# A change to a kernel

A Trainium2 kernel in raw Bass. Each change is traced through the code before it is run; then its result is given, and at the end why.

## The inputs

From the reference program:

~~~python
D_MODEL = 1024
BATCH = 1
SEQ = 512
DEPTH = 1
D_LRU = 1024
LRU_HEADS = 16
LRU_HEAD_DIM = D_LRU // LRU_HEADS
CONV_WIDTH = 4
LRU_C = 8.0
D_POOL = 512
POOL_WINDOWS = (2, 4, 8, 16)
POOL_GROUPS = len(POOL_WINDOWS)
POOL_GROUP_DIM = D_POOL // POOL_GROUPS
D_IN = 2 * D_LRU + D_POOL + 2 * D_MODEL
N_GROUPS = 4
EXPERTS_PER_GROUP = 8
N_EXPERTS = N_GROUPS * EXPERTS_PER_GROUP
TOP_K_EXPERT = 2
D_EXPERT = 512
EXPERT_BLOCK = 256
PLE_DIM = 256
EPS = 1e-6
kernel_name = "hybrid_rglru_pool_hmoe_ple"
_drawn_inputs = setup_inputs
def setup_inputs(seed: int = 0) -> dict:
    key = jax.random.key(seed)
    ks = jax.random.split(key, 32)
    L, D = DEPTH, D_MODEL
    nrm = lambda k, shape, scale: jax.random.normal(k, shape, jnp.float32) * scale
    a_lo, a_hi = 0.9 ** (1.0 / LRU_C), 0.999 ** (1.0 / LRU_C)
    a0 = jax.random.uniform(ks[9], (L, D_LRU), jnp.float32, a_lo, a_hi)
    return {
        "x": nrm(ks[0], (BATCH, SEQ, D), 1.0),
        "p": nrm(ks[1], (DEPTH, BATCH, SEQ, PLE_DIM), 1.0),
        "norm_mix_g": 1.0 + nrm(ks[2], (L, D), 0.05),
        "w_in": nrm(ks[3], (L, D, D_IN), D ** -0.5),
        "conv_w": nrm(ks[4], (L, CONV_WIDTH, D_LRU), CONV_WIDTH ** -0.5),
        "conv_b": nrm(ks[5], (L, D_LRU), 0.02),
        "w_rg": nrm(ks[6], (L, LRU_HEADS, LRU_HEAD_DIM, LRU_HEAD_DIM), LRU_HEAD_DIM ** -0.5),
        "b_rg": nrm(ks[7], (L, D_LRU), 0.02),
        "w_ig": nrm(ks[8], (L, LRU_HEADS, LRU_HEAD_DIM, LRU_HEAD_DIM), LRU_HEAD_DIM ** -0.5),
        "b_ig": nrm(ks[10], (L, D_LRU), 0.02),
        "lru_lambda": jnp.log(a0) - jnp.log1p(-a0),
        "w_pool": nrm(ks[11], (L, POOL_GROUPS, POOL_GROUP_DIM, POOL_GROUP_DIM), POOL_GROUP_DIM ** -0.5),
        "pool_scale": 1.0 + nrm(ks[12], (L, D_POOL), 0.05),
        "w_up_a": nrm(ks[13], (L, D_LRU, D), D_LRU ** -0.5),
        "w_up_b": nrm(ks[14], (L, D_POOL, D), D_POOL ** -0.5),
        "w_out": nrm(ks[15], (L, D, D), D ** -0.5),
        "norm_ffn_g": 1.0 + nrm(ks[16], (L, D), 0.05),
        "w_router_group": nrm(ks[17], (L, D, N_GROUPS), D ** -0.5),
        "b_router_group": nrm(ks[18], (L, N_GROUPS), 0.01),
        "w_router_expert": nrm(ks[19], (L, D, N_EXPERTS), D ** -0.5),
        "b_router_expert": nrm(ks[20], (L, N_EXPERTS), 0.01),
        "w_gate_e": nrm(ks[21], (L, N_EXPERTS, D, D_EXPERT), D ** -0.5),
        "w_up_e": nrm(ks[22], (L, N_EXPERTS, D, D_EXPERT), D ** -0.5),
        "w_down_e": nrm(ks[23], (L, N_EXPERTS, D_EXPERT, D), D_EXPERT ** -0.5),
        "norm_ple_g": 1.0 + nrm(ks[24], (L, D), 0.05),
        "w_ple": nrm(ks[25], (L, PLE_DIM, D), PLE_DIM ** -0.5),
        "w_ple_gate": nrm(ks[26], (L, D, D), D ** -0.5),
        "final_norm_g": 1.0 + nrm(ks[27], (D,), 0.05),
    }
def setup_inputs(seed=0):
    import zlib
    import numpy as np
    out = dict(_drawn_inputs(seed))
    spreads = {}
    factors = {'b_rg': 23.68,
     'b_ig': 17.827,
     'b_router_group': 3.137,
     'b_router_expert': 3.835,
     'norm_ple_g': 6.846}
    for name, (base, spread) in spreads.items():
        noise = np.random.default_rng([zlib.crc32(name.encode()), seed]).standard_normal(out[name].shape)
        drawn = base * np.exp(spread * noise) if base else spread * noise
        out[name] = __import__('jax').numpy.asarray(drawn.astype(out[name].dtype))
    for name, factor in factors.items():
        out[name] = (out[name] * factor).astype(out[name].dtype)
    return out
~~~

## The kernel

This version passes the check below. Parts that the changes do not touch are left out, as marked.

~~~python
from contextlib import ExitStack
import concourse.bass as bass
from concourse import mybir
ALU = mybir.AluOpType
ACT = mybir.ActivationFunctionType
AX = mybir.AxisListType
F32 = mybir.dt.float32
F32R = mybir.dt.float32r
BF16 = mybir.dt.bfloat16
I32 = mybir.dt.int32
U32 = mybir.dt.uint32
P = 128
EPS = 1e-6
LRU_C = 8.0
WINDOWS = (2, 4, 8, 16)
GELU_CUBIC = 0.044715
GELU_SCALE = 1.5957691216057308
SLOTS = 8
SLOT = 4096
C = 64
UNROLL = 8
BIG = 1e30
def build(nc, x, p, norm_mix_g, w_in, conv_w, conv_b, w_rg, b_rg, w_ig, b_ig, lru_lambda, w_pool, pool_scale,
          w_up_a, w_up_b, w_out, norm_ffn_g, w_router_group, b_router_group, w_router_expert, b_router_expert,
          w_gate_e, w_up_e, w_down_e, norm_ple_g, w_ple, w_ple_gate, final_norm_g, out):
    _, S, D = x.shape
    TT = S // P
    KD = D // P
    NX = conv_w.shape[2] // P
    NB = w_up_b.shape[1] // P
    NG = b_router_group.shape[1]
    NE = b_router_expert.shape[1]
    PG = NE // NG
    FE = w_gate_e.shape[3]
    KF = FE // P
    KP = p.shape[3] // P
    NL = NG + NE
    HALF = D // 2
    FAR = 4096
# ... lines 40 to 44 left out
    FIRST_MERGE = 5
    FIRST_OUT = len(blocks) - 2
# ... lines 47 to 49 left out
    for n, (kind, first, _) in enumerate(blocks):
# ... lines 51 to 55 left out
    y_rows = nc.dram_tensor("expert_rows", [2 * S, D], F32, kind="Internal").ap()
    y_halves = y_rows.rearrange("r (h d) -> (r h) d", h=2)
    ctx = ExitStack()
    with ctx:
        def sb(name, shape, dt=F32):
            return ctx.enter_context(nc.sbuf_tensor(name, shape, dt))
        def sem(name):
            return ctx.enter_context(nc.semaphore(name))
        def sb_twin(name, words):
            offset = -(-nc.sbuf_base // 32) * 32
            return sb(name, [P, words]), [
                nc.alloc_sbuf_tensor_at(f"{name}_rounded{w // SLOT}", [P, min(SLOT, words - w)], F32R, offset=offset + 4 * w)
                for w in range(0, words, SLOT)]
        PAD = WINDOWS[-1]
        W = PAD + S
        ring_words, slot_r = sb_twin("ring", SLOTS * SLOT)
        ring = ring_words[:, :].rearrange("p (s w) -> p s w", s=SLOTS)
        r1, (r1_r,) = sb_twin("r1", KD * S)
        r2, (r2_r,) = sb_twin("r2", KD * S)
        r3, (r3_r,) = sb_twin("r3", KD * S)
        r4, (r4_r,) = sb_twin("r4", NB * W)
        gain = sb("gain", [P, D])
        junk = sb("junk", [P, D])
        h1 = r1[:, :].rearrange("p (i d) -> p i d", i=TT)
        xin = r2[:, :].rearrange("p (i d) -> p i d", i=TT)
        ha = r2[:, :].rearrange("p (c t) -> p c t", c=NX)
        u2 = r2[:, :].rearrange("p (i d) -> p i d", i=TT)
# ... lines 83 to 96 left out
        uT_high = r1_r[:, :].rearrange("p (k t) -> p k t", k=KD)
        uT_low = slot_r[0][:, :].rearrange("p (k t) -> p k t", k=KD)
# ... lines 99 to 103 left out
        merged_low = r3_r[:, :].rearrange("p (k t) -> p k t", k=KD)
        def block_half(slot, h):
            return slot.rearrange("p (k f) -> p k f", k=KD)[:, 4 * h:4 * h + 4, :]
        def high_half(n, h):
            return block_half(slot_r[1 + 2 * (n % 2)][:, :], h)
        def whole_half(n, h):
            return block_half(ring[:, 2 + 2 * (n % 2), :], h)
        def low_half(n, h):
            return block_half(slot_r[2 + 2 * (n % 2)][:, :], h)
        def gate_a(j):
            return (junk, gain)[j % 4 // 2][:, (j % 2) * S:(j % 2 + 1) * S]
# ... lines 115 to 117 left out
        def r3_part(n):
            nonlocal o
            o += n
            return r3[:, o - n:o]
# ... lines 122 to 128 left out
        NV = 8 * NX + NB
# ... lines 130 to 136 left out
        before = sb("before", [P, P], BF16)
# ... lines 138 to 144 left out
        rstd = sb("rstd", [P, 4 * TT])
# ... lines 146 to 162 left out
        bank = [ctx.enter_context(nc.psum_tensor(f"bank{b}", [P, 512], F32)) for b in range(8)]
# ... lines 164 to 167 left out
        gain_in = sem("gain_in")
        slot_full = [sem(f"slot_full{s}") for s in range(SLOTS)]
# ... lines 170 to 179 left out
        norm_done = sem("norm_done")
# ... lines 181 to 183 left out
        ut_ready = sem("ut_ready")
# ... lines 185 to 187 left out
        ut_low = sem("ut_low")
# ... lines 189 to 248 left out
        ple_psum = sem("ple_psum")
        ple_ready = sem("ple_ready")
        h2_ready = sem("h2_ready")
        pg_psum = sem("pg_psum")
        pg_sig = sem("pg_sig")
        h3_ready = sem("h3_ready")
        stored = sem("stored")
        def slots_at(m):
            return 16 * (m // SLOTS + 1)
        bank_read = {"xa": conv_done, "xb": xb_copied, "ya": ya_used, "ga": gate_a_ready, "ua": up_a_used,
                     "gb": gate_b_ready, "ub": up_b_used, "out": h1_ready}
        def split_high(act, n, h):
            act.wait_ge(half_in[n % 2][h], 16 * sum(1 for m, g in halves if m <= n and m % 2 == n % 2 and g == h))
            nc.scalar.activation(high_half(n, h), whole_half(n, h), ACT.Copy).then_inc(high_ready, 1)
        def split_low(eng, api, n, h):
            eng.wait_ge(high_ready, halves.index((n, h)) + 1)
            api.tensor_tensor(low_half(n, h), whole_half(n, h), high_half(n, h),
                              ALU.subtract).then_inc(low_ready[low_engine[n, h]], 1)
        def lows_at(n, h):
            at = [x for x in halves if low_engine[x] == low_engine[n, h]]
            return low_ready[low_engine[n, h]], at.index((n, h)) + 1
        def wslot(n, k):
            return ring[:, n % SLOTS, :].rearrange("p (k f) -> p k f", k=k)
        T_PLE = 0
        T_PG = T_PLE + 1
        s0 = T_PLE % SLOTS
        wple = ring[:, s0, 0:KP * D].rearrange("p (k n) -> p k n", k=KP)
        p_rows = ring[:, s0, KP * D:KP * D + TT * KP * P].rearrange("p (i n) -> p i n", i=TT)
        pT = ring[:, s0, KP * D + TT * KP * P:KP * D + 2 * TT * KP * P].rearrange("p (k t) -> p k t", k=KP)
        y_back = ring[:, (s0 + 3) % SLOTS:(s0 + 3) % SLOTS + 2, :].rearrange("p s (i k d) -> p (s i) k d", i=2, k=2)
        ple = ring[:, (s0 + 5) % SLOTS, :].rearrange("p (i d) -> p i d", i=TT)
        u3T = ring[:, (s0 + 6) % SLOTS, :].rearrange("p (k t) -> p k t", k=KD)
        u3 = u2
        fin = ring[:, (s0 + 7) % SLOTS, :].rearrange("p (i d) -> p i d", i=TT)
        psig = r3[:, 0:2 * HALF].rearrange("p (b d) -> p b d", b=2)
        block = ctx.enter_context(nc.Block())
        @block.sync
        def _(sp):
            for i in range(TT):
                sp.dma_start(xin[:, i, :], x[0, i * P:(i + 1) * P, :]).then_inc(x_in[i], 16)
            def dense(w, k0, cols):
                return w[0].rearrange("(k p) n -> p k n", p=P)[:, k0:k0 + 4, cols:cols + 512]
            def small_loads():
# ... lines 292 to 298 left out
                for w, src in enumerate((w_rg, w_ig)):
                    for odd in range(2):
                        sp.dma_start(diag[64 * odd:64 * odd + 64, :, w, 64 * odd:64 * odd + 64],
                                     src[0].rearrange("(c two) i j -> two i c j", two=2)[odd]).then_inc(lru_in, 16)
                sp.dma_start(wpool, w_pool[0].rearrange("g i j -> i g j")).then_inc(lru_in, 16)
                sp.dma_start(wrt[:, :, 0:NG], w_router_group[0].rearrange("(k p) n -> p k n", p=P)).then_inc(lru_in, 16)
                sp.dma_start(wrt[:, :, NG:NL], w_router_expert[0].rearrange("(k p) n -> p k n", p=P)).then_inc(lru_in, 16)
                sp.dma_start(brt[:, 0:NG], b_router_group[0].partition_broadcast(P)).then_inc(lru_in, 16)
                sp.dma_start(brt[:, NG:NL], b_router_expert[0].partition_broadcast(P)).then_inc(lru_in, 16)
            for n, h in halves:
# ... lines 309 to 319 left out
            def load_expert(m, e):
                n, k, w = m, (KD, KD, KF)[m % 3], (w_gate_e, w_up_e, w_down_e)[m % 3]
                src = w[0, e].rearrange("(k p) n -> p k n", p=P) if isinstance(e, int) else \
                    w[0, bass.ds(e, 1)].rearrange("o (k p) n -> p (o k) n", p=P)
                sp.dma_start(wslot(n, k), src).then_inc(slot_full[n % SLOTS], 16)
# ... lines 325 to 333 left out
            with sp.Fori(0, rounds) as r:
                with sp.Fori(0, NE // UNROLL) as g:
# ... lines 336 to 338 left out
                    def wait_expert_read(m):
                        q = m - SLOTS
                        sp.wait_ge((gate_psum, gate_up_psum, y_psum)[q % 3], n0 + (q // 3 + 1))
# ... lines 342 to 348 left out
                    with sp.Else():
                        wait_expert_read(3 * UNROLL)
                        sp.dma_start(wple, w_ple[0].rearrange("(k p) n -> p k n", p=P)).then_inc(slot_full[s0], 16)
                        sp.dma_start(p_rows, p[0, 0].rearrange("(i p) n -> p i n", p=P)).then_inc(slot_full[s0], 16)
                        wg = w_ple_gate[0].rearrange("(k p) n -> p k n", p=P)
                        for h in range(2):
                            wait_expert_read(3 * UNROLL + 1 + h)
                            sp.dma_start(wslot(T_PG + h, KD), wg[:, :, h * HALF:(h + 1) * HALF]).then_inc(
                                slot_full[(T_PG + h) % SLOTS], 16)
            sp.wait_ge(row_free, rounds * NE + 4)
            for i in range(TT):
                for k in range(2):
                    sp.dma_start(y_back[:, i, k, :], y_rows[k * S + i * P:k * S + (i + 1) * P, :]).then_inc(y_in[i], 16)
            for i in range(TT):
                sp.wait_ge(norm_done, 3 * TT + i + 1)
                sp.dma_start(out[0, i * P:(i + 1) * P, :], fin[:, i, :]).then_inc(stored, 16)
            sp.wait_ge(stored, 16 * TT)
        @block.gpsimd
        def _(pool):
            steps = 0
            def after(ins):
                nonlocal steps
                steps += 1
                ins.then_inc(pool_step, 1)
                pool.wait_ge(pool_step, steps)
            nc.gpsimd.memset(eps[:, :], EPS).then_inc(const_ready, 1)
            nc.gpsimd.memset(ident[:, :], 0.0).then_inc(pool_step, 1)
            nc.gpsimd.memset(before[:, :], 1.0).then_inc(pool_step, 1)
            steps = 2
            pool.wait_ge(pool_step, 2)
            nc.gpsimd.affine_select(out=ident[:, :], in_=ident[:, :], compare_op=ALU.not_equal, fill=1.0, base=0,
                                    pattern=[[-1, P]], channel_multiplier=1).then_inc(const_ready, 1)
            nc.gpsimd.memset(diag[:, :, :, :], 0.0).then_inc(zero_ready, 1)
            nc.gpsimd.affine_select(out=before[:, :], in_=before[:, :], compare_op=ALU.is_gt, fill=0.0, base=0,
                                    pattern=[[1, P]], channel_multiplier=-1).then_inc(const_ready, 1)
            nc.gpsimd.memset(ones[:, :], 1.0).then_inc(const_ready, 1)
            nc.gpsimd.iota(iota[:, :], pattern=[[1, C]], base=0, channel_multiplier=0,
                           allow_small_or_imprecise_dtypes=True).then_inc(const_ready, 1)
# ... lines 387 to 396 left out
            def low(n):
                for h in range(2):
                    if low_engine[n, h] == "pool":
                        split_low(pool, nc.gpsimd, n, h)
# ... lines 401 to 420 left out
            low(5)
            pool.wait_ge(rounds_ready, 1)
            rounds = pool.value_load(rounds_i[0:1, 0:1], min_val=1, max_val=S // C)
            pool.sem_inc(row_free, 4)
            last_row = pool.to_reg(4 * S - 1)
            def release_row(n0, m):
                pool.wait_ge(scattered[m % 4], n0 * 4 + 16 * (m // 4 + 1))
                pool.sem_inc(row_free, 1)
            with pool.Fori(0, rounds) as r:
                with pool.Fori(0, NE // UNROLL) as g:
                    n0 = pool.snap((r * (NE // UNROLL) + g) * UNROLL)
                    for m in range(UNROLL):
                        pool.wait_ge(y_stored, n0 + (m + 2))
                        pool.sem_inc(rows_taken, 1)
                        nc.gpsimd.indirect_dma_start(
# ... lines 436 to 439 left out
                            release_row(n0, m - 2)
                    for m in (UNROLL - 2, UNROLL - 1):
                        release_row(n0, m)
        @block.scalar
        def _(act):
            steps = 0
            def after(ins):
                nonlocal steps
                steps += 1
                ins.then_inc(act_chain, 1)
                act.wait_ge(act_chain, steps)
            act.dma_start(gain[:, :], norm_mix_g[0].partition_broadcast(P)).then_inc(gain_in, 16)
            def norm(q, src):
                after(nc.scalar.activation(junk[:, :], src, ACT.Square, accum_out=ssq[:, q:q + 1]))
                nc.scalar.activation(std[:, q:q + 1], ssq[:, q:q + 1], ACT.Sqrt, bias=eps[:, 0:1],
                                     scale=1.0 / D).then_inc(std_done, 1)
            def copy_transposed(q, dst, banks):
                i, h = q // 2, q % 2
                act.wait_ge(ut_psum, q + 1)
                dst_k = dst[:, 4 * h:4 * h + 4, (i % TT) * P:(i % TT + 1) * P]
                nc.scalar.activation(dst_k, bank[banks[q % 4]][:, :].rearrange("p (k t) -> p k t", k=4),
                                     ACT.Copy).then_inc(ut_ready, 1)
            act.wait_ge(const_ready, 1)
            for i in range(TT):
# ... lines 464 to 477 left out
            def conv_tap(c):
                t = position["xa", c]
                act.wait_ge(tile_done, t + 1)
                if c >= 4:
                    act.wait_ge(gates_psum, c - 3)
                    act.wait_ge(scan_done, c - 3)
                nc.scalar.activation(xc[:, c % 4, :], bank[t % 4][:, :], ACT.Identity, bias=col(4, c),
                                     scale=tap(3, c)).then_inc(conv_base, 1)
            def lru_gates(c):
                b = c % 2
                act.wait_ge(gates_psum, c + 1)
                if c >= 2:
                    act.wait_ge(scan_done, c - 1)
                after(nc.scalar.activation(lru_t[:, b, :], bank[4 + 2 * b][:, :], ACT.Sigmoid, bias=col(5, c)))
                nc.scalar.activation(lru_i[:, b, :], bank[5 + 2 * b][:, :], ACT.Sigmoid, bias=col(6, c)).then_inc(i_ready, 1)
                nc.scalar.activation(lru_t[:, b, :], lru_t[:, b, :], ACT.Tanh, scale=decay[:, c:c + 1]).then_inc(tanh_ready, 1)
                act.wait_ge(tanh_ready, c + 1)
                act.wait_ge(sqrt_free, c + 1)
                nc.scalar.activation(lru_t[:, b, :], lru_t[:, b, :], ACT.Sqrt, scale=-4.0).then_inc(sqrt_ready, 1)
            def pool_copy(g):
                t = position["xb", g]
                act.wait_ge(tile_done, t + 1)
                nc.scalar.activation(xbp[:, g, PAD:W], bank[t % 4][:, :], ACT.Copy).then_inc(xb_copied, 1)
            def gelu(c):
                t = position["ya", c]
                b = c % 2
                act.wait_ge(tile_done, t + 1)
                if c >= 2:
                    act.wait_ge(ya_used, c - 1)
                nc.scalar.activation(gel[:, b, :], bank[t % 4][:, :], ACT.Square).then_inc(sq_ready, 1)
                act.wait_ge(garg_ready, c + 1)
                nc.scalar.activation(gel[:, b, :], gel[:, b, :], ACT.Sigmoid, scale=GELU_SCALE).then_inc(gsig_ready, 1)
            def ha_split(c):
                act.wait_ge(ha_ready, c + 1)
                nc.scalar.activation(ha_high[:, c, :], ha[:, c, :], ACT.Copy).then_inc(ha_high_ready, 1)
            def pool_scaled(g):
                act.wait_ge(mixed, g + 1)
                nc.scalar.activation(hb_high[:, g, :], bank[4 + g][:, :], ACT.Copy,
                                     scale=prm[:, 8 * NX + g:8 * NX + g + 1]).then_inc(hb_ready, 1)
            def merge_gate(kind, j):
                t = position[kind, j]
                act.wait_ge(tile_done, t + 1)
                if kind == "gb":
                    nc.scalar.activation(merged[:, j, :], bank[t % 4][:, :], ACT.Sigmoid).then_inc(gate_b_ready, 1)
                else:
                    if j >= 4:
                        act.wait_ge(merged_sum, j - 3)
                    nc.scalar.activation(gate_a(j), bank[t % 4][:, :], ACT.Sigmoid).then_inc(gate_a_ready, 1)
            def merged_split(j):
                act.wait_ge(merged_sum, j + 1)
                nc.scalar.activation(merged_high[:, j, :], merged[:, j, :], ACT.Copy).then_inc(merged_high_ready, 1)
            for t, (kind, c) in enumerate(tiles):
# ... lines 530 to 548 left out
                if t >= 2 and tiles[t - 2][0] == "xa":
                    lru_gates(tiles[t - 2][1])
            act.dma_start(gain[:, :], norm_ffn_g[0].partition_broadcast(P)).then_inc(gain_in, 16)
            for i in range(TT):
                act.wait_ge(h1_ready, TT + i + 1)
# ... lines 554 to 560 left out
            nc.scalar.activation(g4[:, 3, :, :], g4[:, 0, :, :], ACT.Exp).then_inc(gexp_ready, 1)
            act.wait_ge(ediff_ready, 1)
            nc.scalar.activation(t4[:, 7, :], t4[:, 6, :], ACT.Exp).then_inc(eexp_ready, 1)
            act.wait_ge(rounds_ready, 1)
            rounds = act.value_load(rounds_i[0:1, 0:1], min_val=1, max_val=S // C)
            def copy_rows(n):
                act.wait_ge(xrow_psum, n)
                nc.scalar.activation(xrow, bank[0][:, :], ACT.Copy).then_inc(xrow_ready, 1)
            def copy_xT(b, n):
                act.wait_ge(xT_psum, n)
                nc.scalar.activation(xT[:, b, :, :].rearrange("p (h j) c -> p j h c", h=2),
                                     bank[4][:, :].rearrange("p (j h c) -> p j h c", j=4, h=2), ACT.Copy).then_inc(xT_ready, 1)
            copy_rows(1)
            copy_xT(0, 1)
# ... lines 575 to 580 left out
                        nc.scalar.activation(sig, bank[2][:, 0:FE // 2], ACT.Sigmoid).then_inc(sig_ready, 1)
                        copy_rows(n0 + (m + 2))
                        copy_xT(1 - b, n0 + (m + 2))
            for i in range(TT):
                for h in range(2):
                    q = 2 * i + h
                    act.wait_ge(ple_psum, q + 1)
                    nc.scalar.activation(ple[:, i, h * HALF:(h + 1) * HALF], bank[q % 4][:, :], ACT.Copy).then_inc(ple_ready, 1)
            act.dma_start(gain[:, :], norm_ple_g[0].partition_broadcast(P)).then_inc(gain_in, 16)
            for i in range(TT):
                act.wait_ge(h2_ready, i + 1)
                norm(2 * TT + i, h1[:, i, :])
                if i >= 1:
                    copy_transposed(2 * (2 * TT + i - 1), u3T, (4, 5, 6, 7))
                    copy_transposed(2 * (2 * TT + i - 1) + 1, u3T, (4, 5, 6, 7))
            copy_transposed(6 * TT - 2, u3T, (4, 5, 6, 7))
            copy_transposed(6 * TT - 1, u3T, (4, 5, 6, 7))
            act.wait_ge(norm_done, 3 * TT)
            act.dma_start(gain[:, :], final_norm_g.partition_broadcast(P)).then_inc(gain_in, 16)
            for i in range(TT):
                for h in range(2):
                    q = 2 * i + h
                    act.wait_ge(pg_psum, q + 1)
                    if q >= 2:
                        act.wait_ge(h3_ready, q - 1)
                    nc.scalar.activation(psig[:, q % 2, :], bank[q % 4][:, :], ACT.Sigmoid).then_inc(pg_sig, 1)
                act.wait_ge(h3_ready, 2 * i + 2)
                norm(3 * TT + i, h1[:, i, :])
        @block.vector
        def _(dve):
            v = nc.vector
            steps = 0
            def after(ins):
                nonlocal steps
                steps += 1
                ins.then_inc(dve_chain, 1)
                dve.wait_ge(dve_chain, steps)
            def normalise(q, src, dst):
                dve.wait_ge(std_done, q + 1)
                after(v.reciprocal(rstd[:, q:q + 1], std[:, q:q + 1]))
                v.scalar_tensor_tensor(out=dst, in0=src, scalar=rstd[:, q:q + 1], in1=gain[:, :], op0=ALU.mult,
                                       op1=ALU.mult).then_inc(norm_done, 1)
            def uT_split(q):
                i, h = q // 2, q % 2
                dve.wait_ge(ut_ready, q + 1)
                part = slice(4 * h, 4 * h + 4), slice(i * P, (i + 1) * P)
                v.tensor_tensor(uT_low[:, part[0], part[1]], bank[4 + q % 4][:, :].rearrange("p (k t) -> p k t", k=4),
                                uT_high[:, part[0], part[1]], ALU.subtract).then_inc(ut_low, 1)
            dve.wait_ge(gain_in, 16)
            for i in range(TT):
                normalise(i, xin[:, i, :], xin[:, i, :])
# ... lines 632 to 659 left out
            def conv(c):
                t = position["xa", c]
                z, y = bank[t % 4], xc[:, c % 4, :]
                dve.wait_ge(conv_base, c + 1)
                for d in (1, 2, 3):
                    ins = v.scalar_tensor_tensor(out=y[:, d:S], in0=z[:, 0:S - d], scalar=tap(3 - d, c), in1=y[:, d:S],
                                                 op0=ALU.mult, op1=ALU.add)
                    if d < 3:
                        after(ins)
                    else:
                        ins.then_inc(conv_done, 1)
# ... lines 671 to 683 left out
            def gelu(c):
                t, b = position["ya", c], c % 2
                y, w = bank[t % 4], gel[:, b, :]
                dve.wait_ge(sq_ready, c + 1)
                after(v.tensor_scalar(w, w, GELU_CUBIC, 1.0, ALU.mult, ALU.add))
                v.tensor_tensor(w, w, y[:, :], ALU.mult).then_inc(garg_ready, 1)
                dve.wait_ge(gsig_ready, c + 1)
                v.tensor_tensor(w, w, y[:, :], ALU.mult).then_inc(ya_used, 1)
                dve.wait_ge(ya_used, c + 1)
                dve.wait_ge(scan_done, c + 1)
                v.tensor_tensor(ha[:, c, :], ha[:, c, :], w, ALU.mult).then_inc(ha_ready, 1)
            def ha_split(c):
                dve.wait_ge(ha_high_ready, c + 1)
                v.tensor_tensor(ha_low[:, c, :], ha[:, c, :], ha_high[:, c, :], ALU.subtract).then_inc(ha_low_ready, 1)
            def pool_split(g):
                dve.wait_ge(hb_ready, g + 1)
                v.scalar_tensor_tensor(out=hb_low[:, g, :], in0=bank[4 + g][:, :],
                                       scalar=prm[:, 8 * NX + g:8 * NX + g + 1], in1=hb_high[:, g, :], op0=ALU.mult,
                                       op1=ALU.subtract).then_inc(hb_low_ready, 1)
            def merge_up(kind, j):
                t = position[kind, j]
                dve.wait_ge(tile_done, t + 1)
                if kind == "ub":
                    dve.wait_ge(gate_b_ready, j + 1)
                    v.tensor_tensor(merged[:, j, :], merged[:, j, :], bank[t % 4][:, :], ALU.mult).then_inc(up_b_used, 1)
                else:
                    dve.wait_ge(gate_a_ready, j + 1)
                    v.tensor_tensor(gate_a(j), gate_a(j), bank[t % 4][:, :], ALU.mult).then_inc(up_a_used, 1)
                    dve.wait_ge(up_a_used, j + 1)
                    v.tensor_tensor(merged[:, j, :], merged[:, j, :], gate_a(j), ALU.add).then_inc(merged_sum, 1)
            def merged_split(j):
                dve.wait_ge(merged_high_ready, j + 1)
                v.tensor_tensor(merged_low[:, j, :], merged[:, j, :], merged_high[:, j, :],
                                ALU.subtract).then_inc(merged_low_ready, 1)
            def residual(q):
                t, h, i = position["out", q], q // TT, q % TT
                dve.wait_ge(tile_done, t + 1)
                dve.wait_ge(x_back[i], 16)
                res = h1[:, i, h * HALF:(h + 1) * HALF]
                v.tensor_tensor(res, res, bank[t % 4][:, :], ALU.add).then_inc(h1_ready, 1)
# ... lines 724 to 750 left out
            def bc(ap, n):
                return ap.unsqueeze(2).to_broadcast([P, ap.shape[1], n])
            def first_max(scores, n, best, index, cands, onehot):
                after(v.tensor_reduce(best, scores, AX.X, ALU.max))
                after(v.tensor_tensor(cands, scores, bc(best, n), ALU.is_equal))
                after(v.scalar_tensor_tensor(out=cands, in0=cands, scalar=-float(C),
                                             in1=iota[:, 0:n].unsqueeze(1).to_broadcast([P, TT, n]),
                                             op0=ALU.mult, op1=ALU.add))
                after(v.tensor_reduce(index, cands, AX.X, ALU.min))
                after(v.tensor_tensor(onehot, cands, bc(index, n), ALU.is_equal))
# ... lines 761 to 801 left out
            def make_pick(b, e):
                where = place[:, e, :] if isinstance(e, int) else place[:, bass.ds(e, 1), :].rearrange("p o i -> p (o i)")
                v.tensor_tensor(pick[:, b, :, :], iota[:, :].unsqueeze(1).to_broadcast([P, TT, C]), bc(where, C),
                                ALU.is_equal).then_inc(pick_ready, 1)
            def make_info(b, e):
                src = info[:, e, :, :] if isinstance(e, int) else \
                    info[:, bass.ds(e, 1), :, :].rearrange("p o i c -> p (o i) c")
                v.tensor_copy(pinfo[:, b, :, :], src).then_inc(pick_ready, 1)
            def take_info(at):
                v.tensor_scalar(row_i[:, at:at + 1], bank[1][:, 0:1], row_base[:, 0:1], None, ALU.add).then_inc(info_ready, 1)
                v.tensor_copy(gate_c[:, at:at + 1], bank[1][:, 1:2]).then_inc(info_ready, 1)
# ... lines 813 to 843 left out
            dve.wait_ge(pT_psum, 1)
            for k in range(KP):
                v.tensor_copy(pT[:, k, :], bank[4 + k][:, :]).then_inc(pT_ready, 1)
            for i in range(TT):
                dve.wait_ge(y_in[i], 32)
                after(v.tensor_tensor(y_back[:, i, 0, :], y_back[:, i, 0, :], y_back[:, i, 1, :], ALU.add))
                v.tensor_tensor(h1[:, i, :], h1[:, i, :], y_back[:, i, 0, :], ALU.add).then_inc(h2_ready, 1)
            dve.wait_ge(gain_in, 48)
            for i in range(TT):
                normalise(2 * TT + i, h1[:, i, :], u3[:, i, :])
            dve.wait_ge(h2_ready, TT)
            dve.wait_ge(ple_ready, 2 * TT)
            for i in range(TT):
                for h in range(2):
                    q = 2 * i + h
                    cols = slice(h * HALF, (h + 1) * HALF)
                    dve.wait_ge(pg_sig, q + 1)
                    after(v.tensor_tensor(psig[:, q % 2, :], psig[:, q % 2, :], ple[:, i, cols], ALU.mult))
                    v.tensor_tensor(h1[:, i, cols], h1[:, i, cols], psig[:, q % 2, :], ALU.add).then_inc(h3_ready, 1)
                dve.wait_ge(gain_in, 64)
                dve.wait_ge(h3_ready, 2 * i + 2)
                normalise(3 * TT + i, h1[:, i, :], fin[:, i, :])
        @block.tensor
        def _(pe):
            def mm(*a, **k):
                return nc.tensor.matmul(*a, **k)
            pe.wait_ge(const_ready, 2)
            def transpose_rows(q, src, banks):
                i, h = q // 2, q % 2
                if h == 0:
                    pe.wait_ge(norm_done, i + 1)
                if q % (2 * TT) >= 4:
                    pe.wait_ge(ut_low if q < 2 * TT else ut_ready, q - 3)
                for k in range(4):
                    ins = nc.tensor.transpose(bank[banks[q % 4]][:, k * P:(k + 1) * P],
                                              src[:, i % TT, (4 * h + k) * P:(4 * h + k + 1) * P], ident[:, :])
                ins.then_inc(ut_psum, 1)
# ... lines 881 to 883 left out
            nc.tensor.transpose(bank[0][:, 0:NV], vecs[0:NV, :], ident[0:NV, 0:NV]).then_inc(vec_psum, 1)
            pe.wait_ge(ut_low, 2 * TT)
            def lru_gates(c):
                pe.wait_ge(conv_done, c + 1)
                if c >= 2:
                    pe.wait_ge(i_ready, c - 1)
                if c == 0:
                    pe.wait_ge(lru_in, 16 * 9)
                for w in range(2):
                    ins = mm(bank[4 + 2 * (c % 2) + w][:, :], diag[:, c, w, :], xc[:, c % 4, :], start=True, stop=True)
                ins.then_inc(gates_psum, 1)
            def mix(g):
                pe.wait_ge(pooled, g + 1)
                if g % 2 == 0:
                    pe.wait_ge(i_ready, NX - 1 + g // 2)
                mm(bank[4 + g][:, :], wpool[:, g, :], xbp[:, g, PAD:W], start=True, stop=True).then_inc(mixed, 1)
            moving = {"xa": (uT_high, uT_low), "xb": (uT_high, uT_low), "ya": (uT_high, uT_low), "ga": (uT_high, uT_low), "gb": (uT_high, uT_low),
                      "ua": (ha_high, ha_low), "ub": (hb_high, hb_low)}
            for t, (kind, c) in enumerate(tiles):
# ... lines 903 to 927 left out
                    for p_, (still, stream) in enumerate(passes):
                        ins = mm(dst, still, stream, start=(k == 0 and p_ == 0), stop=(k == k_tiles - 1 and p_ == 2))
                ins.then_inc(tile_done, 1)
                if kind == "out" and c > TT:
                    transpose_rows(2 * (c - 1), u2, (4, 5, 6, 7))
                    transpose_rows(2 * (c - 1) + 1, u2, (4, 5, 6, 7))
                if t >= 2 and tiles[t - 2][0] == "xa":
                    lru_gates(tiles[t - 2][1])
                if t // 4 == FIRST_MERGE - 1 and t % 4 >= 2:
                    mix(2 * (t % 4) - 4)
                    mix(2 * (t % 4) - 3)
            pe.wait_ge(h1_ready, 2 * TT)
            def logits(i):
                pe.wait_ge(ut_ready, 2 * (TT + i + 1))
                for k in range(KD):
                    ins = mm(bank[0][:, i * 64:i * 64 + NL], u2T[:, k, i * P:(i + 1) * P], wrt[:, k, :],
                             start=(k == 0), stop=(k == KD - 1))
                return ins
            for i in range(TT - 1):
                logits(i)
            transpose_rows(4 * TT - 2, u2, (4, 5, 6, 7))
            transpose_rows(4 * TT - 1, u2, (4, 5, 6, 7))
            logits(TT - 1).then_inc(logits_psum, 1)
            pe.wait_ge(routed_ready, 1)
            pe.wait_ge(const_ready, 8)
# ... lines 953 to 960 left out
            def gather(b):
                for i in range(TT):
                    for h in range(2):
                        ins = mm(bank[0][h * C:(h + 1) * C, :], pick[:, b, i, :], u2[:, i, h * HALF:(h + 1) * HALF],
                                 start=(i == 0), stop=(i == TT - 1))
                ins.then_inc(xrow_psum, 1)
            def gather_info(b):
                for i in range(TT):
                    for h in range(2):
                        ins = mm(bank[1][h * C:(h + 1) * C, 0:2], pick[:, b, i, :], pinfo[:, b, i, :],
                                 start=(i == 0), stop=(i == TT - 1))
                ins.then_inc(info_psum, 1)
            def transpose_x():
                for j in range(4):
                    ins = nc.tensor.transpose(bank[4][:, j * P:(j + 1) * P], xrow[:, j * P:(j + 1) * P], ident[:, :])
                ins.then_inc(xT_psum, 1)
# ... lines 977 to 1020 left out
            last = pe.snap(rounds * (16 * 3 * NE // SLOTS))
            pe.wait_ge(y_stored, rounds * NE + 1)
            pe.wait_ge(xT_ready, rounds * NE + 1)
            pe.wait_ge(info_ready, rounds * (2 * NE) + 2)
            pe.wait_ge(slot_full[s0], last + slots_at(T_PLE) + 16)
            for i in range(TT):
                for k in range(KP):
# ... lines 1028 to 1030 left out
            for i in range(TT):
                for h in range(2):
                    q = 2 * i + h
                    if q >= 4:
                        pe.wait_ge(ple_ready, q - 3)
                    for k in range(KP):
                        ins = mm(bank[q % 4][:, :], pT[:, k, i * P:(i + 1) * P], wple[:, k, h * HALF:(h + 1) * HALF],
                                 start=(k == 0), stop=(k == KP - 1))
                    ins.then_inc(ple_psum, 1)
            pe.wait_ge(ple_ready, 2 * TT)
            def ple_gate(i):
                pe.wait_ge(ut_ready, 2 * (2 * TT + i + 1))
                for h in range(2):
                    q = 2 * i + h
                    n = T_PG + h
                    if i == 0:
                        pe.wait_ge(slot_full[n % SLOTS], last + slots_at(n))
                    if q >= 4:
                        pe.wait_ge(pg_sig, q - 3)
                    for k in range(KD):
                        ins = mm(bank[q % 4][:, :], u3T[:, k, i * P:(i + 1) * P], wslot(n, KD)[:, k, :],
                                 start=(k == 0), stop=(k == KD - 1))
                    ins.then_inc(pg_psum, 1)
            for i in range(TT):
                transpose_rows(2 * (2 * TT + i), u3, (4, 5, 6, 7))
                transpose_rows(2 * (2 * TT + i) + 1, u3, (4, 5, 6, 7))
                if i >= 1:
                    ple_gate(i - 1)
            ple_gate(TT - 1)
_INS = ["x", "p", "norm_mix_g", "w_in", "conv_w", "conv_b", "w_rg", "b_rg", "w_ig", "b_ig", "lru_lambda", "w_pool",
        "pool_scale", "w_up_a", "w_up_b", "w_out", "norm_ffn_g", "w_router_group", "b_router_group", "w_router_expert",
        "b_router_expert", "w_gate_e", "w_up_e", "w_down_e", "norm_ple_g", "w_ple", "w_ple_gate", "final_norm_g"]
_OUTS = [((1, 512, 1024), "float32")]
def kernel(**inputs):
# ... lines 1065 to 1070 left out
    for name in _INS:
        a = _np.ascontiguousarray(inputs[name])
        arrays[f"in_{name}_dram"] = a
        args.append(nc.dram_tensor(f"in_{name}_dram", a.shape, _mybir.dt.from_np(a.dtype), kind="ExternalInput").ap())
    for i, (shape, dtype) in enumerate(_OUTS):
        dt = _mybir.dt.from_np(_np.dtype(dtype))
        args.append(nc.dram_tensor(f"out_{i}_dram", shape, dt, kind="ExternalOutput").ap())
# ... lines 1078 to 1082 left out
~~~

## The check

Each version is built for the chip and then run in the instruction-level simulator with its race detector on. The run must end, and the outputs must be finite and agree with the reference within bounds. A version can fail by a data race, a semaphore race, a deadlock, NaN or inf, wrong values, a read of memory that it has not written, or a refusal by the build. The simulator fills memory that was never written with NaN and refuses most reads of bytes that still belong to an earlier tile.

## Change 1, to the kernel above

~~~diff
--- before.py
+++ after.py
@@ -249,6 +249,9 @@
         ple_psum = sem("ple_psum")
         ple_ready = sem("ple_ready")
         h2_ready = sem("h2_ready")
+        pg_high_ready = sem("pg_high_ready")
+        pg_low_ready = [sem(f"pg_low_ready{h}") for h in range(2)]
+        final_gain_in = sem("final_gain_in")
         pg_psum = sem("pg_psum")
         pg_sig = sem("pg_sig")
         h3_ready = sem("h3_ready")
@@ -264,6 +267,10 @@
             eng.wait_ge(high_ready, halves.index((n, h)) + 1)
             api.tensor_tensor(low_half(n, h), whole_half(n, h), high_half(n, h),
                               ALU.subtract).then_inc(low_ready[low_engine[n, h]], 1)
+        def gate_low(eng, api, h):
+            eng.wait_ge(pg_high_ready, h + 1)
+            api.tensor_tensor(gate_part("low", h), gate_part("whole", h), gate_part("high", h),
+                              ALU.subtract).then_inc(pg_low_ready[h], 1)
         def lows_at(n, h):
             at = [x for x in halves if low_engine[x] == low_engine[n, h]]
             return low_ready[low_engine[n, h]], at.index((n, h)) + 1
@@ -275,12 +282,16 @@
         wple = ring[:, s0, 0:KP * D].rearrange("p (k n) -> p k n", k=KP)
         p_rows = ring[:, s0, KP * D:KP * D + TT * KP * P].rearrange("p (i n) -> p i n", i=TT)
         pT = ring[:, s0, KP * D + TT * KP * P:KP * D + 2 * TT * KP * P].rearrange("p (k t) -> p k t", k=KP)
-        y_back = ring[:, (s0 + 3) % SLOTS:(s0 + 3) % SLOTS + 2, :].rearrange("p s (i k d) -> p (s i) k d", i=2, k=2)
-        ple = ring[:, (s0 + 5) % SLOTS, :].rearrange("p (i d) -> p i d", i=TT)
-        u3T = ring[:, (s0 + 6) % SLOTS, :].rearrange("p (k t) -> p k t", k=KD)
+        y_back = ring[:, 5:7, :].rearrange("p s (i k d) -> p (s i) k d", i=2, k=2)
+        ple = ring[:, 7, :].rearrange("p (i d) -> p i d", i=TT)
         u3 = u2
-        fin = ring[:, (s0 + 7) % SLOTS, :].rearrange("p (i d) -> p i d", i=TT)
-        psig = r3[:, 0:2 * HALF].rearrange("p (b d) -> p b d", b=2)
+        u3T_high = slot_r[0][:, :].rearrange("p (k t) -> p k t", k=KD)
+        u3T_low = merged_low
+        psig = r4[:, 0:2 * HALF].rearrange("p (b d) -> p b d", b=2)
+        final_gain = r4[:, 2 * HALF:4 * HALF]
+        def gate_part(kind, h):
+            of = {"whole": ring[:, T_PG + h, :], "low": slot_r[T_PG + h][:, :], "high": slot_r[T_PG + 2 + h][:, :]}[kind]
+            return of.rearrange("p (k f) -> p k f", k=KD)
         block = ctx.enter_context(nc.Block())
         @block.sync
         def _(sp):
@@ -359,9 +370,10 @@
             for i in range(TT):
                 for k in range(2):
                     sp.dma_start(y_back[:, i, k, :], y_rows[k * S + i * P:k * S + (i + 1) * P, :]).then_inc(y_in[i], 16)
+            sp.dma_start(final_gain, final_norm_g.partition_broadcast(P)).then_inc(final_gain_in, 16)
             for i in range(TT):
                 sp.wait_ge(norm_done, 3 * TT + i + 1)
-                sp.dma_start(out[0, i * P:(i + 1) * P, :], fin[:, i, :]).then_inc(stored, 16)
+                sp.dma_start(out[0, i * P:(i + 1) * P, :], u3[:, i, :]).then_inc(stored, 16)
             sp.wait_ge(stored, 16 * TT)
         @block.gpsimd
         def _(pool):
@@ -440,6 +452,7 @@
                             release_row(n0, m - 2)
                     for m in (UNROLL - 2, UNROLL - 1):
                         release_row(n0, m)
+            gate_low(pool, nc.gpsimd, 1)
         @block.scalar
         def _(act):
             steps = 0
@@ -561,6 +574,8 @@
             nc.scalar.activation(g4[:, 3, :, :], g4[:, 0, :, :], ACT.Exp).then_inc(gexp_ready, 1)
             act.wait_ge(ediff_ready, 1)
             nc.scalar.activation(t4[:, 7, :], t4[:, 6, :], ACT.Exp).then_inc(eexp_ready, 1)
+            act.wait_ge(norm_done, 2 * TT)
+            act.dma_start(gain[:, :], norm_ple_g[0].partition_broadcast(P)).then_inc(gain_in, 16)
             act.wait_ge(rounds_ready, 1)
             rounds = act.value_load(rounds_i[0:1, 0:1], min_val=1, max_val=S // C)
             def copy_rows(n):
@@ -581,22 +596,27 @@
                         nc.scalar.activation(sig, bank[2][:, 0:FE // 2], ACT.Sigmoid).then_inc(sig_ready, 1)
                         copy_rows(n0 + (m + 2))
                         copy_xT(1 - b, n0 + (m + 2))
-            for i in range(TT):
-                for h in range(2):
-                    q = 2 * i + h
-                    act.wait_ge(ple_psum, q + 1)
-                    nc.scalar.activation(ple[:, i, h * HALF:(h + 1) * HALF], bank[q % 4][:, :], ACT.Copy).then_inc(ple_ready, 1)
-            act.dma_start(gain[:, :], norm_ple_g[0].partition_broadcast(P)).then_inc(gain_in, 16)
+            last = act.snap(rounds * (16 * 3 * NE // SLOTS))
+            for h in range(2):
+                act.wait_ge(slot_full[T_PG + h], last + slots_at(T_PG + h))
+                nc.scalar.activation(gate_part("high", h), gate_part("whole", h), ACT.Copy).then_inc(pg_high_ready, 1)
+            def copy_ple(q):
+                act.wait_ge(ple_psum, q + 1)
+                nc.scalar.activation(ple[:, q // 2, (q % 2) * HALF:(q % 2 + 1) * HALF], bank[q % 4][:, :],
+                                     ACT.Copy).then_inc(ple_ready, 1)
+            for q in range(2 * TT - 2):
+                copy_ple(q)
             for i in range(TT):
                 act.wait_ge(h2_ready, i + 1)
                 norm(2 * TT + i, h1[:, i, :])
-                if i >= 1:
-                    copy_transposed(2 * (2 * TT + i - 1), u3T, (4, 5, 6, 7))
-                    copy_transposed(2 * (2 * TT + i - 1) + 1, u3T, (4, 5, 6, 7))
-            copy_transposed(6 * TT - 2, u3T, (4, 5, 6, 7))
-            copy_transposed(6 * TT - 1, u3T, (4, 5, 6, 7))
-            act.wait_ge(norm_done, 3 * TT)
-            act.dma_start(gain[:, :], final_norm_g.partition_broadcast(P)).then_inc(gain_in, 16)
+                if i == 0:
+                    copy_ple(2 * TT - 2)
+                    copy_ple(2 * TT - 1)
+                else:
+                    copy_transposed(2 * (2 * TT + i - 1), u3T_high, (4, 5, 6, 7))
+                    copy_transposed(2 * (2 * TT + i - 1) + 1, u3T_high, (4, 5, 6, 7))
+            copy_transposed(6 * TT - 2, u3T_high, (4, 5, 6, 7))
+            copy_transposed(6 * TT - 1, u3T_high, (4, 5, 6, 7))
             for i in range(TT):
                 for h in range(2):
                     q = 2 * i + h
@@ -615,17 +635,17 @@
                 steps += 1
                 ins.then_inc(dve_chain, 1)
                 dve.wait_ge(dve_chain, steps)
-            def normalise(q, src, dst):
+            def normalise(q, src, dst, by=gain[:, :]):
                 dve.wait_ge(std_done, q + 1)
                 after(v.reciprocal(rstd[:, q:q + 1], std[:, q:q + 1]))
-                v.scalar_tensor_tensor(out=dst, in0=src, scalar=rstd[:, q:q + 1], in1=gain[:, :], op0=ALU.mult,
+                v.scalar_tensor_tensor(out=dst, in0=src, scalar=rstd[:, q:q + 1], in1=by, op0=ALU.mult,
                                        op1=ALU.mult).then_inc(norm_done, 1)
-            def uT_split(q):
-                i, h = q // 2, q % 2
+            def uT_split(q, high=uT_high, low=uT_low):
+                i, h = q // 2 % TT, q % 2
                 dve.wait_ge(ut_ready, q + 1)
                 part = slice(4 * h, 4 * h + 4), slice(i * P, (i + 1) * P)
-                v.tensor_tensor(uT_low[:, part[0], part[1]], bank[4 + q % 4][:, :].rearrange("p (k t) -> p k t", k=4),
-                                uT_high[:, part[0], part[1]], ALU.subtract).then_inc(ut_low, 1)
+                v.tensor_tensor(low[:, part[0], part[1]], bank[4 + q % 4][:, :].rearrange("p (k t) -> p k t", k=4),
+                                high[:, part[0], part[1]], ALU.subtract).then_inc(ut_low, 1)
             dve.wait_ge(gain_in, 16)
             for i in range(TT):
                 normalise(i, xin[:, i, :], xin[:, i, :])
@@ -844,15 +864,25 @@
             dve.wait_ge(pT_psum, 1)
             for k in range(KP):
                 v.tensor_copy(pT[:, k, :], bank[4 + k][:, :]).then_inc(pT_ready, 1)
-            for i in range(TT):
+            gate_low(dve, v, 0)
+            def add_experts(i):
                 dve.wait_ge(y_in[i], 32)
                 after(v.tensor_tensor(y_back[:, i, 0, :], y_back[:, i, 0, :], y_back[:, i, 1, :], ALU.add))
                 v.tensor_tensor(h1[:, i, :], h1[:, i, :], y_back[:, i, 0, :], ALU.add).then_inc(h2_ready, 1)
+            add_experts(0)
             dve.wait_ge(gain_in, 48)
             for i in range(TT):
+                if i + 1 < TT:
+                    add_experts(i + 1)
                 normalise(2 * TT + i, h1[:, i, :], u3[:, i, :])
+                if i >= 1:
+                    uT_split(2 * (2 * TT + i - 1), u3T_high, u3T_low)
+                    uT_split(2 * (2 * TT + i - 1) + 1, u3T_high, u3T_low)
+            uT_split(6 * TT - 2, u3T_high, u3T_low)
+            uT_split(6 * TT - 1, u3T_high, u3T_low)
             dve.wait_ge(h2_ready, TT)
             dve.wait_ge(ple_ready, 2 * TT)
+            dve.wait_ge(final_gain_in, 16)
             for i in range(TT):
                 for h in range(2):
                     q = 2 * i + h
@@ -860,9 +890,8 @@
                     dve.wait_ge(pg_sig, q + 1)
                     after(v.tensor_tensor(psig[:, q % 2, :], psig[:, q % 2, :], ple[:, i, cols], ALU.mult))
                     v.tensor_tensor(h1[:, i, cols], h1[:, i, cols], psig[:, q % 2, :], ALU.add).then_inc(h3_ready, 1)
-                dve.wait_ge(gain_in, 64)
                 dve.wait_ge(h3_ready, 2 * i + 2)
-                normalise(3 * TT + i, h1[:, i, :], fin[:, i, :])
+                normalise(3 * TT + i, h1[:, i, :], u3[:, i, :], final_gain)
         @block.tensor
         def _(pe):
             def mm(*a, **k):
@@ -873,7 +902,8 @@
                 if h == 0:
                     pe.wait_ge(norm_done, i + 1)
                 if q % (2 * TT) >= 4:
-                    pe.wait_ge(ut_low if q < 2 * TT else ut_ready, q - 3)
+                    norm_ = q // (2 * TT)
+                    pe.wait_ge(*((ut_low, q - 3), (ut_ready, q - 3), (ut_low, q - 2 * TT - 3))[norm_])
                 for k in range(4):
                     ins = nc.tensor.transpose(bank[banks[q % 4]][:, k * P:(k + 1) * P],
                                               src[:, i % TT, (4 * h + k) * P:(4 * h + k + 1) * P], ident[:, :])
@@ -928,9 +958,9 @@
                     for p_, (still, stream) in enumerate(passes):
                         ins = mm(dst, still, stream, start=(k == 0 and p_ == 0), stop=(k == k_tiles - 1 and p_ == 2))
                 ins.then_inc(tile_done, 1)
-                if kind == "out" and c > TT:
-                    transpose_rows(2 * (c - 1), u2, (4, 5, 6, 7))
-                    transpose_rows(2 * (c - 1) + 1, u2, (4, 5, 6, 7))
+                if kind == "out" and c > TT + 1:
+                    transpose_rows(2 * (c - 2), u2, (4, 5, 6, 7))
+                    transpose_rows(2 * (c - 2) + 1, u2, (4, 5, 6, 7))
                 if t >= 2 and tiles[t - 2][0] == "xa":
                     lru_gates(tiles[t - 2][1])
                 if t // 4 == FIRST_MERGE - 1 and t % 4 >= 2:
@@ -943,8 +973,11 @@
                     ins = mm(bank[0][:, i * 64:i * 64 + NL], u2T[:, k, i * P:(i + 1) * P], wrt[:, k, :],
                              start=(k == 0), stop=(k == KD - 1))
                 return ins
-            for i in range(TT - 1):
-                logits(i)
+            logits(0)
+            logits(1)
+            transpose_rows(4 * TT - 4, u2, (4, 5, 6, 7))
+            transpose_rows(4 * TT - 3, u2, (4, 5, 6, 7))
+            logits(2)
             transpose_rows(4 * TT - 2, u2, (4, 5, 6, 7))
             transpose_rows(4 * TT - 1, u2, (4, 5, 6, 7))
             logits(TT - 1).then_inc(logits_psum, 1)
@@ -1038,25 +1071,29 @@
                                  start=(k == 0), stop=(k == KP - 1))
                     ins.then_inc(ple_psum, 1)
             pe.wait_ge(ple_ready, 2 * TT)
-            def ple_gate(i):
-                pe.wait_ge(ut_ready, 2 * (2 * TT + i + 1))
-                for h in range(2):
-                    q = 2 * i + h
-                    n = T_PG + h
-                    if i == 0:
-                        pe.wait_ge(slot_full[n % SLOTS], last + slots_at(n))
-                    if q >= 4:
-                        pe.wait_ge(pg_sig, q - 3)
-                    for k in range(KD):
-                        ins = mm(bank[q % 4][:, :], u3T[:, k, i * P:(i + 1) * P], wslot(n, KD)[:, k, :],
-                                 start=(k == 0), stop=(k == KD - 1))
-                    ins.then_inc(pg_psum, 1)
-            for i in range(TT):
+            def ple_gate(i, h):
+                q = 2 * i + h
+                pe.wait_ge(ut_low, 2 * (TT + i + 1))
+                if i == 0:
+                    pe.wait_ge(pg_low_ready[h], 1)
+                if q >= 4:
+                    pe.wait_ge(pg_sig, q - 3)
+                cols = slice(i * P, (i + 1) * P)
+                for k in range(KD):
+                    wh, wl = gate_part("high", h)[:, k, :], gate_part("low", h)[:, k, :]
+                    for p_, (still, stream) in enumerate(((u3T_high, wh), (u3T_high, wl), (u3T_low, wh))):
+                        ins = mm(bank[q % 4][:, :], still[:, k, cols], stream, start=(k == 0 and p_ == 0),
+                                 stop=(k == KD - 1 and p_ == 2))
+                ins.then_inc(pg_psum, 1)
+            for i in range(TT):
+                if i >= 1:
+                    ple_gate(i - 1, 0)
                 transpose_rows(2 * (2 * TT + i), u3, (4, 5, 6, 7))
                 transpose_rows(2 * (2 * TT + i) + 1, u3, (4, 5, 6, 7))
                 if i >= 1:
-                    ple_gate(i - 1)
-            ple_gate(TT - 1)
+                    ple_gate(i - 1, 1)
+            ple_gate(TT - 1, 0)
+            ple_gate(TT - 1, 1)
 _INS = ["x", "p", "norm_mix_g", "w_in", "conv_w", "conv_b", "w_rg", "b_rg", "w_ig", "b_ig", "lru_lambda", "w_pool",
         "pool_scale", "w_up_a", "w_up_b", "w_out", "norm_ffn_g", "w_router_group", "b_router_group", "w_router_expert",
         "b_router_expert", "w_gate_e", "w_up_e", "w_down_e", "norm_ple_g", "w_ple", "w_ple_gate", "final_norm_g"]
~~~

### Trace

1. Diff, in order (S=512, TT=4, KD=8, SLOTS=8, s0=0, T_PG=1).
 - New semaphores `pg_high_ready`, `pg_low_ready[0..1]`, `final_gain_in`.
 - `gate_low`: low = whole − high, for half h of the gate weight.
 - Views: `y_back` moves to slots 5, 6 and `ple` to 7; `u3T_high` is slot 0, `u3T_low` is r3, `psig` and `final_gain` are in r4. Gate whole/low use slots 1, 2; high uses 3, 4. `fin` is gone.
 - sync: DMA of `final_gain`; stores read `u3`.
 - gpsimd: `gate_low(..., 1)` after its loops.
 - scalar: the norm_ple gain loads before the experts; high copies; `copy_ple` reordered; copies go to `u3T_high`; final gain load removed.
 - vector: `normalise` takes `by`; `uT_split` is generalised; `add_experts` is interleaved; splits in the tail.
 - tensor: `transpose_rows` wait by norm; second-norm transposes one tile later; `ple_gate(i, h)` in three passes, h=0 placed before the transposes.

2. r4 size. r4 has NB*W = 4*528 = 2112 words. `psig` takes 0..1023 and `final_gain` 1024..2047. Both fit. Which expert-phase buffers live in r4 is in lines left out, so whether the `final_gain` DMA meets one of them is not decided here.

3. Are slots 3 and 4 free when ScalarE writes the high parts? Their last expert loads in a group are m=19 and m=20, the up and down weights of expert 6. ScalarE has then passed `copy_xT(1 - b, n0 + (m + 2))` for m=7, a wait on a TensorE transpose. The Trainium skill's TensorE page says MATMULs complete in program order, so earlier reads are finished; the exact place of those reads is in left-out lines. The loads shown in the `sp.Else()` branch go only to slots 0, 1, 2. Nothing printed conflicts.

4. Semaphore counts for the weights. `last` = rounds*(16*3*32/8) = rounds*192, and `slots_at(1)` = `slots_at(2)` = 16. That is the value TensorE waited for before. High copies raise `pg_high_ready` to 1 then 2; VectorE waits for 1, GpSimd for 2. Each `pg_low_ready[h]` has one increment and a wait for 1. `gate_low` touches SBUF only, so GpSimd's lack of PSUM access does not bar it. Closed.

5. Could `u3T_high` overwrite `wple` or `pT` in slot 0 while they are read? The first write is `copy_transposed(16, ...)`, after `act.wait_ge(ut_psum, 17)`. TensorE issues that transpose after `pe.wait_ge(ple_ready, 2 * TT)`, hence after all eight PLE groups. Closed.

6. Gain. The early load follows `act.wait_ge(norm_done, 2 * TT)`, so both norms have read the old gain, and `gain_in` goes 32 to 48, matching `dve.wait_ge(gain_in, 48)`. Whether `gain` is scratch in the expert phase is in left-out lines. `final_gain` is awaited by `final_gain_in` 16 before `normalise(12, ...)`.

7. Stores from `u3`. `normalise(12 + i)` rewrites row i after `h3_ready` 2i+2, which follows `pg_sig` and `pg_psum` for that i, and the transposes of row i precede those groups. Closed.

8. Second-norm transposes. Out tiles c=6, 7 now issue q=8..11, and q=12, 13 follow `logits(1)`, which waits `ut_ready` 12. That count is met by copies 8..11, already transposed. Then q=12 waits `norm_done` 7 and `ut_ready` 9. `logits(2)` waits 14 after q=12, 13 are issued. Every q from 8 to 15 is issued once. The printed lines show no cycle; ScalarE's loop body is partly left out.

9. `ut_low` counts. The first norm leaves 8. Split q=16 makes 9, and q=20 waits 20−8−3 = 9, freeing bank 4. `ple_gate(0, h)` waits 2*(4+0+1) = 10, splits 16 and 17. Row i=2 waits 14, splits 20 and 21. Counts agree.

10. Operands. `uT_split` has one PSUM input; `ple_gate` has float32r on both sides, 128 stationary columns, 512 moving columns, one bank. The group starts once and stops once over 24 passes. Legal.

11. Tail, first trips. ScalarE: high 0, high 1, `copy_ple` 0..5, `norm(8)`, `copy_ple` 6, 7. TensorE's q=7 PLE group waits `ple_ready` 4, already met. VectorE: `add_experts(0)`, `add_experts(1)`, `normalise(8)`. TensorE transposes 16, 17. ScalarE `norm(9)`, then copies 16, 17; VectorE `normalise(9)`, splits 16, 17, giving `ut_low` 10. No blockage.

12. TensorE i=1: `ple_gate(0, 0)` is q=0, with no `pg_sig` wait; transposes 18, 19; `ple_gate(0, 1)` is q=1. i=2: `ple_gate(1, 0)` is q=2, needs `ut_low` 12. ScalarE does `norm(10)` and copies 18, 19; VectorE `normalise(10)` and splits 18, 19 reach 12. Then transposes 20, 21 and `ple_gate(1, 1)`, q=3. Progress continues.

13. TensorE i=3, the last trip: `ple_gate(i - 1, 0)` is `ple_gate(2, 0)`, so q=4. Its `ut_low` wait of 14 is met, since ScalarE at i=3 does `norm(11)` and copies 20, 21, and VectorE splits them. Next comes `if q >= 4: pe.wait_ge(pg_sig, q - 3)`, a wait for `pg_sig` ≥ 1. Who gives the first `pg_sig`? Only `nc.scalar.activation(psig..., ACT.Sigmoid).then_inc(pg_sig, 1)`, which ScalarE reaches after the calls `copy_transposed(6 * TT - 2, ...)` and `copy_transposed(6 * TT - 1, ...)`.

14. Those calls are q=22 and 23, and wait `ut_psum` 23 and 24. The transposes supplying these counts are `transpose_rows(22)` and `(23)` in TensorE's i=3 trip, placed after `ple_gate(2, 0)`. At that point `ut_psum` is 22. TensorE waits for `pg_sig` 1 and ScalarE for `ut_psum` 23. The Trainium skill's overview gives each engine its own instruction stream, synchronised by semaphores, so neither can pass its wait. Before the change the transposes preceded `ple_gate(i - 1)`, so 22 and 23 were issued before the wait.

15. VectorE cannot help: after splits 20, 21 it waits in `uT_split(22)` for `ut_ready` 23, which ScalarE would give. The sync engine waits for `norm_done` 13. All four stand still.

16. Ranking: the cycle of steps 13 and 14 holds on every schedule. The r4 and early-gain reuse in steps 2 and 6 rest on left-out lines and show no fault in the printed ones. The forecast is a deadlock in the PLE gate tail.

Verdict before the run: it deadlocks (chance of passing: 3 in 100).

### Result

The version deadlocked.

~~~text
DeadlockException: Deadlock detected!
simulate(): machine quiescent with 51 timeline(s) still parked — deadlock:
  core 0 I-1041: parked on SemWait { wait: SyncWait { sync_type: semaphore, id: 132, ant_name: Some("ut_psum"), wait_mode: sem_ge_imm, wait_value: Some(23), wait_reg: None }, receive_overhead_ns: 8 }
  core 0 I-1993: parked on SemWait { wait: SyncWait { sync_type: semaphore, id: 133, ant_name: Some("ut_ready"), wait_mode: sem_ge_imm, wait_value: Some(23), wait_reg: None }, receive_overhead_ns: 7 }
  core 0 I-341: parked on SemWait { wait: SyncWait { sync_type: semaphore, id: 129, ant_name: Some("norm_done"), wait_mode: sem_ge_imm, wait_value: Some(13), wait_reg: None }, receive_overhead_ns: 0 }
[cut]
~~~

## Trying a fix

Steps 13 to 15 found this: `ut_psum` 23 is ScalarE's wait, `ut_ready` 23 VectorE's, `norm_done` 13 the sync engine's; TensorE's `pg_sig` line is cut. Transposes 22 and 23 must precede `ple_gate(2, 0)`; the earlier trips can keep the new order.

~~~diff
--- before.py
+++ after.py
@@ -1087,8 +1087,10 @@
                 ins.then_inc(pg_psum, 1)
             for i in range(TT):
-                if i >= 1:
+                if 1 <= i < TT - 1:
                     ple_gate(i - 1, 0)
                 transpose_rows(2 * (2 * TT + i), u3, (4, 5, 6, 7))
                 transpose_rows(2 * (2 * TT + i) + 1, u3, (4, 5, 6, 7))
+                if i == TT - 1:
+                    ple_gate(i - 1, 0)
                 if i >= 1:
                     ple_gate(i - 1, 1)
~~~

Transposes 22 and 23 need `norm_done` 12 and `ut_low` 11 and 12, none of which needs `pg_sig`. ScalarE then copies them and gives `pg_sig` 1, since `pg_psum` 1 to 4 stand already. Each gate group still runs once and in q order, so no count moves. The remaining risk is a fault hidden by the deadlock, such as a reuse of r4 or r3 that rests on left-out lines, or a value error. Chance of passing: 86 in 100.

The patched version passed the check.

The pass confirms that the cycle is gone and that the deadlock hid no fault the check can see; the patched version was not run on a chip. The patch cures the fault. It gives up one thing: in the last trip, group q = 4 no longer comes ahead of the transposes. "must precede" holds only while ScalarE keeps its order; giving the first `pg_sig` before `copy_transposed(6 * TT - 2, ...)` is another place to mend, not run.

## Why change 1 failed

The deciding rule comes from the code's waits, with the Trainium skill's overview: each engine runs its own instruction stream and synchronises only by semaphores, so a wait whose count depends on a later instruction of the same engine never ends. A chip would hang too (not run).

In the kernel before the change both transposes of row i came before `ple_gate(i - 1)`, so the last two were issued before q = 4.

The trace in hindsight. The forecast of the trace was right, by the true cause. Steps 13 and 14 decided it, and step 15 named the other engines' waits that the message prints.

Recounts of `ut_low` 9, 10 and 14, the 24 passes and r4's 2112 words agree.

Steps 2, 3, 6 and 8 rested partly on left-out lines. The pass of the patched version, which keeps those edits, settles them for the checker, not for the chip.

To carry over. When a wait on one engine moves ahead of instructions that it used to follow, check, for each trip in which the wait is active, that nothing which leads to its count, directly or through other engines, needs an instruction now placed behind it. Here the buffer-reuse wait of `ple_gate` first becomes active in the last trip.
